# A change to a kernel

A Trainium2 kernel in raw Bass. Each change is traced through the code before it is run; then its result is given, and at the end why.

## The inputs

From the reference program:

~~~python
D_MODEL = 1024
BATCH = 1
SEQ = 4096
DEPTH = 1
CHUNK = 64
N_MIXERS = 4
HEAD_DIM = 64
W_MIX = D_MODEL
N_HEADS = W_MIX // HEAD_DIM
N_KV_HEADS = 4
KV_W = N_KV_HEADS * HEAD_DIM
SWA_WINDOW = 128
SWA_PREV_CHUNKS = SWA_WINDOW // CHUNK - 1
CHUNK_PREV = 8
REL_CLIP = 128
CONV_WIDTH = 3
N_MEM = 256
MEM_HEADS = 4
MEM_HEAD_DIM = 128
MEM_W = MEM_HEADS * MEM_HEAD_DIM
BRANCH_W = W_MIX + MEM_W
DECAY_LORA = 64
ICLR_LORA = 64
RWKV_HEADS = N_HEADS
RWKV_HEAD_DIM = HEAD_DIM
GN_EPS = 64e-5
NORM_EPS = 1e-6
NEG_INF = -1e30
P_A = 3 * W_MIX
P_B = W_MIX + 2 * KV_W
P_C = 3 * W_MIX
P_D = 3 * W_MIX + DECAY_LORA + ICLR_LORA
P_MIX = (P_A, P_B, P_C, P_D)
kernel_name = 'interleaved_chunk_causal_hybrid_trunk'
_drawn_inputs = setup_inputs
def setup_inputs(seed: int = 0) -> dict:
    key = jax.random.key(seed)
    ks = jax.random.split(key, 26)
    f32 = jnp.float32
    def nrm(k, shape, scale):
        return jax.random.normal(k, shape, f32) * scale
    n_a, n_b, n_c, n_d = _n_of(0), _n_of(1), _n_of(2), _n_of(3)
    extra = BRANCH_W + MEM_W
    return {
        'x': nrm(ks[0], (BATCH, SEQ, D_MODEL), 1.0),
        'mem': nrm(ks[1], (BATCH, N_MEM, D_MODEL), 1.0),
        'pre_norm': 1.0 + nrm(ks[2], (DEPTH, D_MODEL), 0.1),
        'post_norm': 1.0 + nrm(ks[3], (DEPTH, D_MODEL), 0.1),
        'mem_norm': 1.0 + nrm(ks[4], (DEPTH, D_MODEL), 0.1),
        'w_mem_kv': nrm(ks[5], (DEPTH, D_MODEL, 2 * MEM_W), D_MODEL ** -0.5),
        'w_out': nrm(ks[6], (DEPTH, BRANCH_W, D_MODEL), BRANCH_W ** -0.5),
        'w_in_a': nrm(ks[7], (n_a, D_MODEL, P_A + extra), D_MODEL ** -0.5),
        'conv_a': nrm(ks[8], (n_a, CONV_WIDTH, W_MIX), CONV_WIDTH ** -0.5),
        'w_in_b': nrm(ks[9], (n_b, D_MODEL, P_B + extra), D_MODEL ** -0.5),
        'sinks_b': nrm(ks[10], (n_b, N_HEADS), 1.0),
        'w_in_c': nrm(ks[11], (n_c, D_MODEL, P_C + extra), D_MODEL ** -0.5),
        'relbias_c': nrm(ks[12], (n_c, N_HEADS, 2 * REL_CLIP + 1), 0.5),
        'w_in_d': nrm(ks[13], (n_d, D_MODEL, P_D + extra), D_MODEL ** -0.5),
        'mu_d': jax.random.uniform(ks[14], (n_d, P_D), f32, 0.0, 1.0),
        'w0_d': jax.random.uniform(ks[15], (n_d, W_MIX), f32, -2.0, 4.0),
        'w2_d': nrm(ks[16], (n_d, DECAY_LORA, W_MIX), DECAY_LORA ** -0.5),
        'a0_d': nrm(ks[17], (n_d, W_MIX), 0.5),
        'a2_d': nrm(ks[18], (n_d, ICLR_LORA, W_MIX), ICLR_LORA ** -0.5),
        'kk_d': 0.85 + nrm(ks[19], (n_d, W_MIX), 0.1),
        'ka_d': 1.0 + nrm(ks[20], (n_d, W_MIX), 0.1),
        'rk_d': nrm(ks[21], (n_d, W_MIX), 0.1),
        'lnw_d': 1.0 + nrm(ks[22], (n_d, W_MIX), 0.1),
        'lnb_d': nrm(ks[23], (n_d, W_MIX), 0.02),
    }
def setup_inputs(seed=0):
    import zlib
    import numpy as np
    out = dict(_drawn_inputs(seed))
    spreads = {}
    factors = {'mem_norm': 7.083}
    for name, (base, spread) in spreads.items():
        noise = np.random.default_rng([zlib.crc32(name.encode()), seed]).standard_normal(out[name].shape)
        drawn = base * np.exp(spread * noise) if base else spread * noise
        out[name] = __import__('jax').numpy.asarray(drawn.astype(out[name].dtype))
    for name, factor in factors.items():
        out[name] = (out[name] * factor).astype(out[name].dtype)
    return out
~~~

## The kernel

This version passes the check below. Parts that the changes do not touch are left out, as marked.

~~~python
from contextlib import ExitStack
import concourse.bass as bass
from concourse import mybir
P = 128
D = 1024
SEQ = 4096
T = 512
NT = SEQ // T
SUB = T // P
KT = D // P
HK = KT // 2
CONV = 3
HALO = CONV - 1
MH = 4
HD = 128
NM = 256
MT = NM // P
BR = D + MH * HD
BT = BR // P
HALF = 512
EPS = 1e-6
SCALE = HD ** -0.5
MACROS = NT // 2
PAIRS = 20
PRODUCTS = 7
ALL_PAIRS = MACROS * PAIRS
UNITS0 = PAIRS * PRODUCTS
KINDS = ["m", "m"] + ["c", "u", "b", "g"] * 4 + ["q", "q"]
FIRST_C, FIRST_Q = 2, 18
LAST_ROWS = list(range(18, PAIRS)) + list(range(18))
R1, R5, R6, R3, R7, R2, R4, M0, M1 = range(PRODUCTS + 2)
SLOTS = 4
CHUNKS = 6
UNIT = 2 * HALF
X_AFTER = {2: 0, 3: 2, 4: 1, 5: 3}
OUT = MACROS
OUT_PAIRS = NT * SUB // 2
LAST_PAIR = ALL_PAIRS + OUT_PAIRS - 1
FIRST_ORDER = [R1, R5, R6, R3, R7, R2, R4, M0, M1]
OUT_ORDER = [R1, R5, R6, R3, M0, R7, R2, M1, R4]
OUT_STEPS = [(ALL_PAIRS + j, r) for j in range(OUT_PAIRS) for r in (OUT_ORDER if j else FIRST_ORDER)]
OUT_X_AT = {122: 0, 123: 1, 124: 3, 125: 2}
OUT_RAW_AT = 127
KV_BLOCKS = 2 * MH
KV_AT = [18 + 2 * b for b in range(KV_BLOCKS)]
HEADS = NT * MH
SCORE_AT = [34 + 79 * n // (HEADS - 1) for n in range(HEADS)]
TURN_AT = [s + 3 for s in SCORE_AT]
WEIGH_AT = [s + 4 for s in SCORE_AT]
FIRST_TWO = [(p, r) for r in range(PRODUCTS) for p in range(2)]
ORDER = FIRST_TWO + [(p, r) for p in range(2, ALL_PAIRS) for r in range(PRODUCTS)]
UNIT_OF = {}
KV_UNIT = {}
# ... lines 54 to 59 left out
FIRST_OUT = len(UNIT_OF) + len(KV_UNIT)
for _p, _r in OUT_STEPS:
    UNIT_OF[_p, _r] = len(UNIT_OF) + len(KV_UNIT)
ALL_UNITS = len(UNIT_OF) + len(KV_UNIT)
BUILT = {u: n for n, u in enumerate(sorted([u for (p, r), u in UNIT_OF.items() if p < PAIRS or p >= ALL_PAIRS]
                                           + list(KV_UNIT.values())))}
LOADS = {}
# ... lines 67 to 70 left out
PLACE, TIMES, WAS = {}, {}, {}
# ... lines 72 to 85 left out
def row_of(p):
    return p % PAIRS if p < (MACROS - 1) * PAIRS else LAST_ROWS[p % PAIRS]
def kind_of(p):
    return KINDS[row_of(p)] if p < ALL_PAIRS else "y"
def count(kinds, p):
    return sum(kind_of(n) in kinds for n in range(p))
def built_pair(p):
    return p if p < PAIRS else PAIRS + p - ALL_PAIRS
def trunk(nc, x, x_t, mem, in_gains, post_g, conv, w_in, w_kv, w_conv, w_mem, out):
    f32 = mybir.dt.float32
    f32r = mybir.dt.float32r
    ALU = mybir.AluOpType
    ACT = mybir.ActivationFunctionType
    AX = mybir.AxisListType
    with ExitStack() as ctx:
        base = -(-nc.sbuf_base // 64) * 64
        KB = 1024
        def at(name, offset, shape, dt=f32):
            return nc.alloc_sbuf_tensor_at(name, [P] + list(shape), dt, offset=base + offset)
        def sem(name):
            return ctx.enter_context(nc.semaphore(name))
# ... lines 107 to 111 left out
        X_AT = 140 * KB
        x_in = at("x_in", X_AT, [2, KT, T])
        Z_AT = 172 * KB
        zb = at("zb", Z_AT, [4, HALO + T])
        M_AT = Z_AT + 4 * (HALO + T) * 4
        mix = at("mix", M_AT, [4, T])
        U_AT = M_AT + 8 * KB
# ... lines 119 to 122 left out
        Q_AT = U_AT + 8 * KB
# ... lines 124 to 126 left out
        S_AT = Q_AT + 6 * KB
        st_w = at("st_w", S_AT, [2, HALF])
        C_AT = S_AT + 4 * KB
# ... lines 130 to 168 left out
        XP = len(x_res)
        post_gain = at("post_gain", Q_AT + 2 * KB, [D])
        psum = ctx.enter_context(nc.psum_tensor("banks", [P, 8, HALF], f32))
# ... lines 172 to 182 left out
        w_split = nc.dram_tensor("w_split", [UNITS0, P, UNIT], f32, kind="Internal").ap()
        mem_kept = nc.dram_tensor("mem_kept", [NT * SUB, P, MH, P], f32, kind="Internal").ap()
        q_kept = nc.dram_tensor("q_kept", [MACROS, MH, 2, P, T], f32, kind="Internal").ap()
        m_kept = nc.dram_tensor("m_kept", [MACROS, MH, 2, P, T], f32, kind="Internal").ap()
        g_kept = nc.dram_tensor("g_kept", [NT * SUB, 2, P, HK, P], f32, kind="Internal").ap()
# ... lines 188 to 213 left out
        t_made = sem("t_made")
        hop_hi_done = sem("hop_hi_done")
        hop_lo_done = sem("hop_lo_done")
# ... lines 217 to 271 left out
        Y_OF = [Y11, Y12, Y12, Y22, Y11, Y21, Y21]
        WM_HI = [x_r[:, 0, 0:HK, :], x_r[:, 1, 0:HK, :]]
        WM_LO = [x_r[:, 0, HK:, :], x_r[:, 1, HK:, :]]
        def flat(ap):
            return ap.rearrange("p a b -> p (a b)")
        def sums_of(tile):
            return first_sq[:, tile, 0, :] if tile < 2 else acc[:]
        def diag_of(tile):
            return st if tile == 1 else acc
        def raw(p, x):
            n = PLACE[p, x]
            return raws[:, n, :] if n < CHUNKS else first_x12[:, n - CHUNKS, :]
        def raw_landed(eng, p, x):
            eng.wait_ge(raw_dma[PLACE[p, x]], 16 * TIMES[p, x])
        def raw_used(eng, p, x):
            if x in (X11, X21):
                eng.wait_ge(w_sum, sums_before(p, R7))
            else:
                eng.wait_ge(w_lo, BUILT[UNIT_OF[p, {X12: R2, X22: R4, G0: M0, G1: M1}[x]]] + 1)
        def done_with(p, r):
            if kind_of(p) != "y":
                return UNIT_OF[p, r]
            if p == ALL_PAIRS:
                return UNIT_OF[p, {R3: M0, R7: R7, R2: M0, R4: M1}[r]]
            return UNIT_OF[p, {R3: M0, R7: R7, R2: R2, R4: R4}[r]]
        def mix_free(eng, p):
            if p == ALL_PAIRS:
                eng.wait_ge(g_kept_dma, 32 * 4 * MACROS)
            else:
                eng.wait_ge(y_final, 2 * (p - ALL_PAIRS))
        def unit_source(p, r):
            if r in (R1, R2, R4, M0, M1):
                return raw(p, {R1: X11, R2: X12, R4: X22, M0: G0, M1: G1}[r])
            return sums_in(p)[:, 0 if r in (R5, R3) else 1, :]
        def sums_in(p):
            return sqt if p == 1 else st_w
        TEMP = {R3: u2[:], R7: p5[:], R2: s1[:]}
        SECOND = {R3: zb[:, 1, HALO:], R7: zb[:, 3, HALO:], R2: zb[:, 0, HALO:], R4: zb[:, 2, HALO:]}
        def temp(p, r):
            return SECOND[r] if p == 1 else TEMP[r]
        def silu_count(p, r):
            if p < 2:
                return 2 * ORDER_OF[r] - 1 + p
            return 4 * count("mg", p) + ORDER_OF[r]
        OF = {R3: 1, R7: 3, R2: 0, R4: 2}
        ORDER_OF = {R3: 1, R7: 2, R2: 3, R4: 4}
        def temp_free(eng, p, r):
            kind = kind_of(p)
            if kind in "qcy":
                eng.wait_ge({R3: c12_done, R7: c22_done, R2: c11_done}[r], p + 1)
            elif kind == "m":
                eng.wait_ge(silu_done, silu_count(p, r))
            else:
                eng.wait_ge({"u": z_done, "b": b_used, "g": gated}[kind], 4 * conv_group(p) + ORDER_OF[r])
        def sums_before(p, r):
            if p < 2:
                return 2 * min(r, 4) - 1 + p
            return 4 * built_pair(p) + min(r, 4)
        def conv_group(p):
            return (p // PAIRS) * 4 + (row_of(p) - FIRST_C) // 4
        def added_before(tile):
            return (tile - 2) * (KT - 1)
# ... lines 334 to 350 left out
        def normed_for(m, block):
            return 2 * KT * m + (("11", "12", "22", "21") if m == 0 else ("11", "21", "12", "22")).index(block) * HK + HK
        def prefetch_steps(m):
            return (41, 51, 63), (69, 79, 91)
        @block.sync
        def _(sp):
# ... lines 357 to 371 left out
            def load_x(n, m):
                tile, half = n % 2, n // 2
                src = x_t[2 * m + tile] if m < MACROS else w_conv[tile]
                sp.dma_start(x_in[:, tile, half * HK:(half + 1) * HK, :],
                             src[:, half * HK:(half + 1) * HK, :]).then_inc(x_dma[n], 16)
            def load_unit(u, kept):
                slot = u % SLOTS
                sp.wait_ge(unit_done, u - SLOTS + 1)
                sp.dma_start(flat(slots[:, slot, :, :].bitcast(f32)), w_split[kept]).then_inc(slot_dma[slot], 16)
# ... lines 381 to 391 left out
            for u in range(UNITS0):
# ... lines 393 to 396 left out
                if (p, r) == (1, R7):
                    for x in (X11, X21, X22, X12):
                        load_raw(2, x)
                if r == R1 and 1 < p < PAIRS - 1:
                    load_raw(p + 1, X11)
                    load_raw(p + 1, X21)
# ... lines 403 to 408 left out
            for n in range(SLOTS):
                sp.wait_ge(slot_kept[n], 16 * len(range(n, UNITS0, SLOTS)))
            def load_kv(b):
                if b >= 2:
                    sp.wait_ge(w_lo, UNITS0 + 2 * (b - 1))
                sp.dma_start(flat(raw_kv[b % 2]), w_kv[b]).then_inc(kv_dma[b % 2], 16)
            def load_q(n):
                t, h = divmod(n, MH)
                if n >= 2:
                    sp.wait_ge(q_lo_done, n - 1)
                sp.wait_ge(q_kept_dma, 16 * 2 * (t // 2 + 1))
                sp.dma_start(q_raw[n % 2], q_kept[t // 2, h, t % 2]).then_inc(q_dma[n % 2], 16)
            def load_m(n):
                t, h = divmod(n, MH)
                if n >= 2:
                    sp.wait_ge(mem_gated, n - 1)
                else:
                    sp.wait_ge(w_lo, UNITS0 + 2 * KV_BLOCKS)
                sp.wait_ge(m_kept_dma, 16 * 2 * (t // 2 + 1))
                sp.dma_start(m_raw[n % 2], m_kept[t // 2, h, t % 2]).then_inc(m_dma[n % 2], 16)
# ... lines 429 to 479 left out
        def _(pool):
# ... lines 481 to 489 left out
            def kept_as(kept, m, f):
                return kept[m, 2 * f:2 * f + 2].rearrange("f t p n -> p (f t) n")
# ... lines 492 to 508 left out
            def keep_gated(n):
                t, h = divmod(n, MH)
                pool.wait_ge(mem_gated, n + 1)
                pool.dma_start(mem_kept[t * SUB:(t + 1) * SUB, :, h, :].rearrange("s p n -> p s n"),
                               gated_mem[:, n % 2, :].rearrange("p (s n) -> p s n", n=P)).then_inc(mem_kept_dma[n % 2], 16)
# ... lines 514 to 523 left out
            def load_residual(n):
                if n >= XP:
                    pool.wait_ge(out_dma[n % XP], 16 * (n // XP))
                pool.dma_start(x_res[n % XP], x[n * P:(n + 1) * P, :]).then_inc(x_res_dma[n % XP], 16)
# ... lines 528 to 538 left out
            for n in range(XP):
                pool.wait_ge(out_dma[n], 16 * len(range(n, NT * SUB - 1, XP)))
        @block.scalar
        def _(act):
            def first_squares(tile, k):
                act.wait_ge(x_dma[tile + 2 * (k // HK)], 16)
                nc.scalar.activation(first_sq[:, tile, k:k + 2, :], x_in[:, tile, k:k + 2, :],
                                     ACT.Square).then_inc(first_sq_done, 1)
            def square(tile, k):
                src = x_in[:, tile % 2, k, :]
                act.wait_ge(x_dma[tile % 2 + 2 * (k // HK)], 16 * (tile // 2 + 1))
                if k == 0:
                    act.wait_ge(spread_done, tile)
                    nc.scalar.activation(acc[:], src, ACT.Square).then_inc(sq_done, 1)
                else:
                    if added_before(tile) + k > 2:
                        act.wait_ge(acc_done, added_before(tile) + k - 2)
                    nc.scalar.activation(sqt[:, k % 2, :], src, ACT.Square).then_inc(sq_done, 1)
            def root(tile, n=T):
                act.wait_ge(sums_done, tile + 1)
                if tile >= 2:
                    act.wait_ge(rs_done, tile - 1)
                nc.scalar.activation(tok_sd[:, tile % 2, 0:n // P], spread_rs[tile % 2][:, 0:n // P], ACT.Sqrt,
                                     scale=1.0 / D, bias=eps[:]).then_inc(sd_done, 1)
            def build_hi(u, src):
                slot = u % SLOTS
                if u >= SLOTS:
                    act.wait_ge(unit_done, u - SLOTS + 1)
                    if u < UNITS0:
                        act.wait_ge(slot_kept[slot], 16 * (u // SLOTS))
                nc.scalar.activation(slots[:, slot, 0, :], src, ACT.Copy).then_inc(w_hi, 1)
            def unit_hi(p, r):
                if r in (R1, R2, R4, M0, M1):
                    raw_landed(act, p, {R1: X11, R2: X12, R4: X22, M0: G0, M1: G1}[r])
                else:
                    act.wait_ge(w_sum, sums_before(p, r))
                build_hi(UNIT_OF[p, r], unit_source(p, r))
            def ahead(m, step):
                n = step + SLOTS
                if m == 0 and n < UNITS0:
                    unit_hi(*ORDER[n])
                elif m == MACROS - 1 and n >= UNITS0:
                    unit_hi(*OUT_STEPS[n - UNITS0])
                elif m == OUT and n < len(OUT_STEPS):
                    unit_hi(*OUT_STEPS[n])
            def kv_hi(b, half):
                act.wait_ge(kv_dma[b % 2], 16 * (b // 2 + 1))
                build_hi(KV_UNIT[b, half], raw_kv[b % 2][:, half, :])
            def operand_hi(m, r):
                if m:
                    act.wait_ge(unit_done, UNIT_OF[m * PAIRS - 1, r] + 1)
                if m == OUT and r in (R1, R3, R2):
                    act.wait_ge(x_dma[{R1: 0, R3: 3, R2: 2}[r]], 16 * (OUT + 1))
                elif r == R1:
                    act.wait_ge(normed, normed_for(m, "11"))
                elif r == R5:
                    act.wait_ge(t_made, 4 * m + 1)
                elif r == R6:
                    act.wait_ge(t_made, 4 * m + 2)
                elif r == R3:
                    act.wait_ge(normed, normed_for(m, "22"))
                elif r == R2:
                    act.wait_ge(normed, normed_for(m, "21"))
                elif r == R7:
                    act.wait_ge(t_made, 4 * m + 3)
                elif r == R4:
                    act.wait_ge(t_made, 4 * m + 4)
                    if m == 0:
                        act.wait_ge(w_lo, BUILT[UNIT_OF[1, R2]] + 1)
                nc.scalar.activation(hop_hi[:, r, :, :], Y_OF[r], ACT.Copy).then_inc(hop_hi_done, 1)
            def evacuate(p, r):
                m, kind, a = p // PAIRS, kind_of(p), bank_a[p % 2]
                if r in (R1, R5, R6):
                    act.wait_ge(unit_done, UNIT_OF[p, r] + 1)
                if r == R4:
                    act.wait_ge(unit_done, done_with(p, R4) + 1)
                if r == R1:
                    if p >= 2:
                        temp_free(act, p - 1, R2)
                    nc.scalar.activation(temp(p, R2), a, ACT.Copy).then_inc(s1_done, 1)
                elif r == R5:
                    if p >= 2:
                        temp_free(act, p - 1, R7)
                    nc.scalar.activation(temp(p, R7), bank_x[p == 1], ACT.Copy).then_inc(p5_done, 1)
                elif r == R6:
                    if p >= 2:
                        temp_free(act, p - 1, R3)
                    nc.scalar.activation(temp(p, R3), a, ACT.Copy).then_inc(u2_done, 1)
                elif r == R4 and kind in "qc":
                    zb_free(act, p)
                    nc.scalar.activation(zb[:, 2, HALO:], a, ACT.Copy).then_inc(copied, 1)
                elif r == R4 and kind == "y":
                    mix_free(act, p)
                    nc.scalar.activation(mix[:, OF[r], :], a, ACT.Copy).then_inc(copied, 1)
                if kind in "mg" and r in (R3, R7, R2, R4):
                    if kind == "m":
                        if r == R3:
                            if p == 1:
                                pass
                            elif row_of(p):
                                act.wait_ge(m_kept_dma, 16 * (2 * m + 1))
                            elif m:
                                act.wait_ge(g_kept_dma, 32 * 4 * m)
                    if r == R4:
                        if kind == "g" and conv_group(p):
                            act.wait_ge(gated, 4 * conv_group(p))
                        dst, src = (st[:] if kind == "g" else mix[:, OF[r], :]), a
                    else:
                        act.wait_ge({R3: c12_done, R7: c22_done, R2: c11_done}[r], p + 1)
                        src = temp(p, r)
                        dst = src if kind == "g" else mix[:, OF[r], :]
                    if p == 1:
                        dst = SECOND[r]
                    nc.scalar.activation(dst, src, ACT.Silu).then_inc(silu_done, 1)
# ... lines 653 to 665 left out
            def query(n):
                act.wait_ge(q_dma[n % 2], 16 * (n // 2 + 1))
                if n:
                    act.wait_ge(scores_done, n)
                nc.scalar.activation(q_hi[:], q_raw[n % 2], ACT.Copy).then_inc(q_hi_done, 1)
            def soften(n):
                act.wait_ge(nmax_done, n + 1)
                if n >= 2:
                    act.wait_ge(turned_done, n - 1)
                for s in range(SUB):
                    nc.scalar.activation(probs[:, n % 2, s, :], scores[:, s, :], ACT.Exp, scale=SCALE, bias=nmax[:, s:s + 1],
                                         accum_out=rsum[:, s:s + 1]).then_inc(exp_done, 1)
            def turned(n):
                act.wait_ge(turned_done, n + 1)
                if n:
                    act.wait_ge(pv_done, n)
                for a in range(MT):
                    nc.scalar.activation(pt_hi[:, a, :], probs_t[:, a, :], ACT.Copy).then_inc(pt_hi_done, 1)
            def attention(step):
                if step == SCORE_AT[0] - 1:
                    query(0)
                for n in range(HEADS):
                    if step == TURN_AT[n] + 1:
                        turned(n)
                for n in range(HEADS):
                    if step == SCORE_AT[n] + 1:
                        if n + 1 < HEADS:
                            query(n + 1)
                        soften(n)
            def memory(p, r, step):
                if 6 <= step < 6 + KT // 2:
                    for k in (2 * (step - 6), 2 * (step - 6) + 1):
                        act.wait_ge(mem_dma, 16)
                        if k == 0:
                            act.wait_ge(spread_done, NT)
                            nc.scalar.activation(acc[:, 0:NM], mem_in[:, k, :], ACT.Square).then_inc(sq_done, 1)
                        else:
                            if k > 2 or added_before(NT):
                                act.wait_ge(acc_done, added_before(NT) + max(k - 2, 0))
                            nc.scalar.activation(sqt[:, k % 2, 0:NM], mem_in[:, k, :], ACT.Square).then_inc(sq_done, 1)
                if step == 15:
                    act.wait_ge(normed, NT * KT + KT)
                    nc.scalar.activation(mem_hi[:], mem_in[:], ACT.Copy).then_inc(mem_hi_done, 1)
                if step + 1 in KV_AT:
                    for half in range(2):
                        kv_hi(KV_AT.index(step + 1), half)
            act.wait_ge(consts_set, 5)
            nc.scalar.activation(ysd[:, 0:1], eps[:], ACT.Sqrt)
            for k in range(0, KT, 2):
                first_squares(0, k)
            for k in range(0, HK, 2):
                first_squares(1, k)
            root(0)
            for k in range(HK, KT, 2):
                first_squares(1, k)
            unit_hi(0, R1)
            unit_hi(1, R1)
            operand_hi(0, R1)
            root(1)
            unit_hi(0, R5)
            unit_hi(1, R5)
            operand_hi(0, R5)
            for r in range(PRODUCTS):
                if r in (R1, R5, R6):
                    evacuate(0, r)
                    evacuate(1, r)
                if r + 2 < PRODUCTS:
                    operand_hi(0, r + 2)
                ahead(0, 2 * r)
                ahead(0, 2 * r + 1)
                if r not in (R1, R5, R6):
                    evacuate(0, r)
                    evacuate(1, r)
            for p in range(2, ALL_PAIRS):
                m, i = divmod(p, PAIRS)
                for r in range(PRODUCTS):
                    step = i * PRODUCTS + r
                    if m + 1 == MACROS:
                        if step - 1 in KV_AT:
                            keys_values(KV_AT.index(step - 1), 0)
                        if step - 2 in KV_AT and KV_AT.index(step - 2) >= MH:
                            keys_values(KV_AT.index(step - 2), 1)
                        if step == 12:
                            root(NT, NM)
                        attention(step)
                    evacuate(p, r)
                    ahead(m, step)
                    if i == PAIRS - 1 and r != R6 and (m + 1 < OUT or r != R4):
                        operand_hi(m + 1, {R1: R1, R5: R5, R3: R6, R7: R3, R2: R7, R4: R2}[r])
                    if m and step == R5:
                        operand_hi(m, R4)
                    if m + 1 < MACROS:
                        for half, (squares, sums, norms) in enumerate(prefetch_steps(m)):
                            tile = 2 * (m + 1) + half
                            if 0 <= step - squares < KT:
                                square(tile, step - squares)
                            if step == sums + 1:
                                root(tile)
                    else:
                        memory(p, r, step)
            def norm_root(n):
                p = ALL_PAIRS + n // 2
                if n == 0:
                    act.wait_ge(mem_gated, HEADS)
                if n % 2 == 0:
                    act.wait_ge(c12_done, p + 1)
                    act.wait_ge(c11_done, p + 1)
                else:
                    act.wait_ge(copied, count("qcy", p) + 1)
                    act.wait_ge(c22_full, p - ALL_PAIRS + 1)
                if n >= 2:
                    act.wait_ge(ysd_done, n - 1)
# ... lines 778 to 784 left out
            for n, (p, r) in enumerate(OUT_STEPS):
                if r == R1 and p > ALL_PAIRS:
                    norm_root(2 * (p - ALL_PAIRS) - 1)
                if r == M1:
                    norm_root(2 * (p - ALL_PAIRS))
                if r in (R1, R5, R6):
                    evacuate(p, r)
                if UNIT_OF[p, r] == done_with(p, R4) and p < LAST_PAIR:
                    evacuate(p, R4)
                ahead(OUT, n)
                if n == 0:
                    operand_hi(OUT, R2)
                if n == 2:
                    operand_hi(OUT, R4)
                if n == 3:
                    act.wait_ge(w_mem_dma[0], 16)
# ... lines 801 to 817 left out
        def _(dve):
            def add_square(tile, k, n=T):
                dve.wait_ge(sq_done, (tile - 2) * KT + k + 1)
                if k > 1:
                    dve.wait_ge(acc_done, added_before(tile) + k - 1)
                nc.vector.tensor_tensor(acc[:, 0:n], sqt[:, k % 2, 0:n], acc[:, 0:n], ALU.add).then_inc(acc_done, 1)
            def inverse(tile, n=T):
                dve.wait_ge(sd_done, tile + 1)
                if tile >= 2:
                    dve.wait_ge(diag_done, SUB * (tile - 1))
                rs = tok_rs[:, tile % 2, :]
                nc.vector.reciprocal(rs[:, 0:n // P], tok_sd[:, tile % 2, 0:n // P]).then_inc(rs_done, 1)
                dve.wait_ge(rs_done, tile + 1)
                for c in range(n // P):
                    nc.vector.tensor_scalar(diag_of(tile)[:, c * P:(c + 1) * P], ident[:], rs[:, c:c + 1], None,
                                            ALU.mult).then_inc(diag_done, 1)
            def norm(tile, k):
                dve.wait_ge(spread_done, tile + 1)
                row = x_in[:, tile % 2, k, :]
                nc.vector.scalar_tensor_tensor(out=row, in0=row, scalar=gains[:, 0, k:k + 1], in1=spread_rs[tile % 2],
                                               op0=ALU.mult, op1=ALU.mult).then_inc(normed, 1)
            def token_sum(m, n):
                if n == 0:
                    if m < OUT:
                        dve.wait_ge(normed, normed_for(m, "12"))
                    else:
                        dve.wait_ge(x_dma[0], 16 * (OUT + 1))
                        dve.wait_ge(x_dma[1], 16 * (OUT + 1))
                    dst, a, b = Y12, Y12, Y11
                elif n == 1:
                    if m < OUT:
                        dve.wait_ge(normed, normed_for(m, "22"))
                    else:
                        dve.wait_ge(x_dma[3], 16 * (OUT + 1))
                    dve.wait_ge(hop_lo_done, m * PRODUCTS + R5 + 1)
                    dst, a, b = Y12, Y22, Y12
                elif n == 2:
                    dve.wait_ge(t_made, 4 * m + 2)
                    dst, a, b = Y11, Y12, Y11
                else:
                    dve.wait_ge(hop_lo_done, m * PRODUCTS + R2 + 1)
                    dst, a, b = Y21, Y21, Y12
                nc.vector.tensor_tensor(dst, a, b, ALU.subtract).then_inc(t_made, 1)
            def operand_lo(m, r):
                dve.wait_ge(hop_hi_done, m * PRODUCTS + r + 1)
                nc.vector.tensor_tensor(hop_lo[:, r, :, :], Y_OF[r], hop_hi[:, r, :, :].bitcast(f32),
                                        ALU.subtract).then_inc(hop_lo_done, 1)
            def weight_sum(p, r):
                st = sums_in(p)
                if r == R5:
                    raw_landed(dve, p, X21)
                    raw_landed(dve, p, X22)
                    if p >= 2:
                        dve.wait_ge(w_lo, BUILT[UNIT_OF[PAIRS - 1 if p == ALL_PAIRS else p - 1, R3]] + 1)
                    args = st[:, 0, :], raw(p, X21), raw(p, X22), ALU.add
                elif r == R6:
                    raw_landed(dve, p, X11)
                    dve.wait_ge(w_sum, sums_before(p, R5))
                    args = st[:, 1, :], st[:, 0, :], raw(p, X11), ALU.subtract
                elif r == R3:
                    raw_landed(dve, p, X12)
                    dve.wait_ge(w_lo, BUILT[UNIT_OF[p, R5]] + 1)
                    dve.wait_ge(w_sum, sums_before(p, R6))
                    args = st[:, 0, :], raw(p, X12), st[:, 1, :], ALU.subtract
                else:
                    dve.wait_ge(w_lo, BUILT[UNIT_OF[p, R6]] + 1)
                    args = st[:, 1, :], raw(p, X11), raw(p, X21), ALU.subtract
                nc.vector.tensor_tensor(*args).then_inc(w_sum, 1)
            def split_lo(u, src):
                dve.wait_ge(w_hi, BUILT[u] + 1)
                slot = u % SLOTS
                nc.vector.tensor_tensor(slots[:, slot, 1, :], src, slots[:, slot, 0, :].bitcast(f32),
                                        ALU.subtract).then_inc(w_lo, 1)
            def build(p, r):
                if r + 1 in (R5, R6, R3, R7):
                    weight_sum(p, r + 1)
                split_lo(UNIT_OF[p, r], unit_source(p, r))
            def ahead(m, step):
                n = step + SLOTS
                if m == 0 and n < UNITS0:
                    build(*ORDER[n])
                elif m == MACROS - 1 and n >= UNITS0:
                    build(*OUT_STEPS[n - UNITS0])
                elif m == OUT and n < len(OUT_STEPS):
                    build(*OUT_STEPS[n])
            def kv_lo(b, half):
                split_lo(KV_UNIT[b, half], raw_kv[b % 2][:, half, :])
            def keys_values(b):
                dve.wait_ge(kv_hi_done, b + 1)
                if b < MH:
                    nc.vector.tensor_tensor(k_lo[:, b, :], kv_out, k_hi[:, b, :].bitcast(f32),
                                            ALU.subtract).then_inc(kv_lo_done, 1)
                else:
                    cols = slice((b - MH) * HD, (b - MH + 1) * HD)
                    nc.vector.tensor_tensor(v_lo[:, :, cols], v_turned.rearrange("p (a d) -> p a d", a=MT),
                                            v_hi[:, :, cols].bitcast(f32), ALU.subtract).then_inc(kv_lo_done, 1)
            def add(p, r):
                kind = kind_of(p)
                dve.wait_ge(unit_done, done_with(p, r) + 1)
                if r == R3:
                    dve.wait_ge(u2_done, p + 1)
                    src, done = bank_x[p == 1], c12_done
                elif r == R7:
                    dve.wait_ge(p5_done, p + 1)
                    src, done = bank_a[p % 2], c22_done
                else:
                    dve.wait_ge(s1_done, p + 1)
                    src, done = bank_b[p == 1], c11_done
                dst = temp(p, r)
                if kind in "qc":
                    if r == R3:
                        zb_free(dve, p)
                    dst = zb[:, OF[r], HALO:]
                if kind == "y":
                    if r in (R3, R7):
                        mix_free(dve, p)
                    dst = mix[:, OF[r], :]
                nc.vector.tensor_tensor(dst, src, temp(p, r), ALU.add).then_inc(done, 1)
            def use(p, r):
                kind, n, group = kind_of(p), OF[r], conv_group(p)
# ... lines 938 to 958 left out
            def convolve(p, n):
# ... lines 960 to 983 left out
                nc.vector.scalar_tensor_tensor(out=dst, in0=z[:, 1:1 + T], scalar=w[:, 1:2], in1=dst,
                                               op0=ALU.mult, op1=ALU.add).then_inc(tap1_done, 1)
                dve.wait_ge(tap1_done, k + 1)
                dve.wait_ge(halo_in, k + 1)
                nc.vector.scalar_tensor_tensor(out=dst, in0=z[:, 0:T], scalar=w[:, 0:1], in1=dst,
                                               op0=ALU.mult, op1=ALU.add).then_inc(tap0_done, 1)
            def query(n):
                dve.wait_ge(q_hi_done, n + 1)
                nc.vector.tensor_tensor(q_lo[:], q_raw[n % 2], q_hi[:].bitcast(f32), ALU.subtract).then_inc(q_lo_done, 1)
            def row_maxima(n):
                dve.wait_ge(scores_done, n + 1)
                if n:
                    dve.wait_ge(exp_done, n * SUB)
                nc.vector.tensor_reduce(rmax[:], scores, AX.X, ALU.max).then_inc(rmax_done, 1)
                dve.wait_ge(rmax_done, n + 1)
                nc.vector.tensor_scalar(nmax[:], rmax[:], -SCALE, None, ALU.mult).then_inc(nmax_done, 1)
            def soften(n):
                dve.wait_ge(exp_done, (n + 1) * SUB)
                nc.vector.reciprocal(rinv[:], rsum[:]).then_inc(rinv_done, 1)
                dve.wait_ge(rinv_done, n + 1)
                for s in range(SUB):
                    row = probs[:, n % 2, s, :]
                    nc.vector.tensor_scalar(row, row, rinv[:, s:s + 1], None, ALU.mult).then_inc(probs_done, 1)
            def turned(n):
                for a in range(MT):
                    dve.wait_ge(pt_hi_done, MT * n + a + 1)
                    nc.vector.tensor_tensor(pt_lo[:, a, :], probs_t[:, a, :], pt_hi[:, a, :].bitcast(f32),
                                            ALU.subtract).then_inc(pt_lo_done, 1)
            def gate(n):
                dve.wait_ge(pv_done, n + 1)
                dve.wait_ge(m_dma[n % 2], 16 * (n // 2 + 1))
                if n >= 2:
                    dve.wait_ge(mem_kept_dma[n % 2], 16 * (n // 2))
                nc.vector.tensor_tensor(gated_mem[:, n % 2, :], mem_o, m_raw[n % 2], ALU.mult).then_inc(mem_gated, 1)
# ... lines 1018 to 1032 left out
                        soften(n)
            def memory(p, r, step):
                if 7 <= step < 7 + KT // 2:
                    for k in (2 * (step - 7), 2 * (step - 7) + 1):
                        if k == 0:
                            continue
                        dve.wait_ge(sq_done, (NT - 2) * KT + k + 1)
                        if k > 1:
                            dve.wait_ge(acc_done, added_before(NT) + k - 1)
                        nc.vector.tensor_tensor(acc[:, 0:NM], sqt[:, k % 2, 0:NM], acc[:, 0:NM],
                                                ALU.add).then_inc(acc_done, 1)
                if 13 <= step < 15:
                    dve.wait_ge(spread_done, NT + 1)
                    for k in range(HK * (step - 13), HK * (step - 13) + HK):
                        row = mem_in[:, k, :]
                        nc.vector.scalar_tensor_tensor(out=row, in0=row, scalar=gains[:, 1, k:k + 1], in1=spread_rs[NT % 2][:, 0:NM],
                                                       op0=ALU.mult, op1=ALU.mult).then_inc(normed, 1)
                if step == 16:
                    dve.wait_ge(mem_hi_done, 1)
                    nc.vector.tensor_tensor(mem_lo[:], mem_in[:], mem_hi[:].bitcast(f32),
                                            ALU.subtract).then_inc(mem_lo_done, 1)
                if step + 1 in KV_AT:
                    for half in range(2):
                        kv_lo(KV_AT.index(step + 1), half)
            dve.wait_ge(small_dma, 32)
            dve.wait_ge(consts_set, 5)
            def add_first(tile, n):
                sums = first_sq[:, tile, 0:2, :]
                if n < HK:
                    dve.wait_ge(first_sq_done, tile * HK + n + 1)
                if n > 1:
                    dve.wait_ge(first_added, tile * HK + n - 1)
                if n < HK:
                    nc.vector.tensor_tensor(sums, sums, first_sq[:, tile, 2 * n:2 * n + 2, :], ALU.add).then_inc(first_added, 1)
                else:
                    nc.vector.tensor_tensor(sums[:, 0, :], sums[:, 0, :], sums[:, 1, :], ALU.add).then_inc(first_added, 1)
            def sum_first_two(r):
                weight_sum(0, r)
                weight_sum(1, r)
            def split_first(r):
                split_lo(UNIT_OF[0, r], unit_source(0, r))
                split_lo(UNIT_OF[1, r], unit_source(1, r))
            for n in range(1, HK + 1):
                add_first(0, n)
            inverse(0)
            add_first(1, 1)
            for k in range(HK):
                norm(0, k)
            for n in range(2, HK + 1):
                add_first(1, n)
            split_first(R1)
            inverse(1)
            operand_lo(0, R1)
            for k in range(HK):
                norm(1, k)
            token_sum(0, 0)
            sum_first_two(R5)
            for k in range(HK, KT):
                norm(1, k)
            operand_lo(0, R5)
            split_first(R5)
            for r in range(PRODUCTS):
                if r + 2 == R6:
                    token_sum(0, 1)
                if r + 2 == R7:
                    token_sum(0, 2)
                if r + 2 == R2:
                    for k in range(HK, KT):
                        norm(0, k)
                if r + 2 == R4:
                    token_sum(0, 3)
                if r + 2 < R2:
                    sum_first_two(r + 2)
                if r + 2 < PRODUCTS:
                    operand_lo(0, r + 2)
                    split_first(r + 2)
                else:
                    ahead(0, 2 * r)
                    ahead(0, 2 * r + 1)
                if r in (R3, R7, R2):
                    add(0, r)
                    add(1, r)
            for p in range(2, ALL_PAIRS):
                m, i = divmod(p, PAIRS)
                kind = kind_of(p)
                for r in range(PRODUCTS):
                    step = i * PRODUCTS + r
                    if m + 1 == MACROS:
                        if step - 1 in KV_AT and KV_AT.index(step - 1) < MH:
                            keys_values(KV_AT.index(step - 1))
                        if step - 2 in KV_AT and KV_AT.index(step - 2) >= MH:
                            keys_values(KV_AT.index(step - 2))
                        if step == 12:
                            inverse(NT, NM)
                        attention(step)
                    if r in (R3, R7, R2):
                        add(p, r)
                    if r == R1 and p and kind_of(p - 1) == "g":
                        use(p - 1, R4)
                    if kind in "ub":
                        if r in (R3, R7, R2, R4):
                            use(p, r)
                    if kind == "g" and r in (R7, R2, R4):
                        use(p, {R7: R3, R2: R7, R4: R2}[r])
                    if kind == "u" and r == R4:
                        convolve(p, 0)
                    if kind == "b" and r in (R1, R5, R6):
                        convolve(p, r - R1 + 1)
                    ahead(m, step)
                    if i == PAIRS - 1:
                        if r in (R5, R6, R7, R2, R4):
                            operand_lo(m + 1, {R5: R1, R6: R5, R7: R6, R2: R3, R4: R7}[r])
                        if r in (R6, R3):
                            token_sum(m + 1, {R6: 1, R3: 2}[r])
                    if m and step == R1:
                        operand_lo(m, R2)
                        token_sum(m, 3)
                    if m and step == R5:
                        operand_lo(m, R4)
                    if m + 1 < MACROS:
                        for half, (squares, sums, norms) in enumerate(prefetch_steps(m)):
# ... lines 1154 to 1158 left out
                            if 0 <= step - norms < KT:
                                norm(tile, step - norms)
                        if step == 99:
                            token_sum(m + 1, 0)
                    elif step == 130:
                        token_sum(OUT, 0)
                    if m + 1 == MACROS:
                        memory(p, r, step)
            def finish(n):
# ... lines 1168 to 1177 left out
                dve.wait_ge(y_scaled, n + 1)
                nc.vector.tensor_tensor(row, y, row, ALU.add).then_inc(y_final, 1)
            for n, (p, r) in enumerate(OUT_STEPS):
                j = p - ALL_PAIRS
# ... lines 1182 to 1187 left out
                for output in (R3, R7, R2):
                    if UNIT_OF[p, r] == done_with(p, output):
                        add(p, output)
                if r == M1:
                    dve.wait_ge(unit_done, UNIT_OF[p, M1] + 1)
                    dve.wait_ge(c22_done, p + 1)
                    nc.vector.tensor_tensor(mix[:, 3, :], bank_m[p % 2], mix[:, 3, :], ALU.add).then_inc(c22_full, 1)
                if n == 1:
                    operand_lo(OUT, R2)
                    token_sum(OUT, 3)
                if n == 3:
                    operand_lo(OUT, R4)
                ahead(OUT, n)
                if n in (4, 5):
                    half = n - 4
# ... lines 1203 to 1208 left out
            dve.wait_ge(ysq_done, n + 1)
            nc.vector.tensor_scalar(y_bias[:], ysq[:, 1, 0:1], 1.0 / D, EPS, ALU.mult, ALU.add).then_inc(bias_done, 1)
            nc.vector.tensor_tensor(mix[:, 3, :], mix[:, 3, :], post_gain[:, HALF:], ALU.mult).then_inc(y_gained, 1)
            dve.wait_ge(ysq_done, n + 2)
# ... lines 1213 to 1217 left out
            for half in range(2):
                part = row[:, half * HALF:(half + 1) * HALF]
                dve.wait_ge(y_gained, 2)
                nc.vector.scalar_tensor_tensor(out=part, in0=mix[:, 2 + half, :], scalar=yrs[:, 1:2], in1=part,
                                               op0=ALU.mult, op1=ALU.add).then_inc(y_final, 1)
        @block.tensor
        def _(pe):
            def product(dst, left, right, first, last):
                (a, b), (c, d) = left, right
                nc.tensor.matmul(dst, a, c, start=first, stop=False, skip_group_check=True)
                nc.tensor.matmul(dst, a, d, start=False, stop=False, skip_group_check=True)
                return nc.tensor.matmul(dst, b, c, start=False, stop=last, skip_group_check=True)
            def sum_columns(tile, n=T):
                for c in range(n // P):
                    op = nc.tensor.matmul(spread_rs[tile % 2][:, c:c + 1], sums_of(tile)[:, c * P:(c + 1) * P], ones[:, 0:1],
                                          start=True, stop=True)
                op.then_inc(sums_done, 1)
            def sum_first(tile):
                pe.wait_ge(first_added, (tile + 1) * HK)
                sum_columns(tile)
            def sum_tokens(tile, n=T):
                pe.wait_ge(acc_done, added_before(tile + 1))
                pe.wait_ge(normed, 2 * KT * (tile // 2))
                sum_columns(tile, n)
            def spread(tile, n=T):
                pe.wait_ge(diag_done, SUB * tile + n // P)
                nc.tensor.matmul(spread_rs[tile % 2][:, 0:n], ones[:], diag_of(tile)[:, 0:n], start=True,
                                 stop=True).then_inc(spread_done, 1)
            def unit(u):
                return slots[:, u % SLOTS, 0, :], slots[:, u % SLOTS, 1, :]
            def unit_ready(u):
                if u in BUILT:
                    pe.wait_ge(w_lo, BUILT[u] + 1)
                else:
                    pe.wait_ge(slot_dma[u % SLOTS], 16 * LOADS[u])
            def bank_read(p):
                kind = kind_of(p)
                if kind in "qcy":
                    pe.wait_ge(copied, count("qcy", p) + 1)
                elif kind in "mg":
                    pe.wait_ge(silu_done, silu_count(p, R4))
                else:
                    pe.wait_ge(z_done if kind == "u" else b_used, 4 * (conv_group(p) + 1))
            def multiply(p, r):
# ... lines 1262 to 1267 left out
                if i == 0:
                    pe.wait_ge(hop_lo_done, m * PRODUCTS + r + 1)
                if r == R1 and p >= 2:
                    bank_read(p - 2)
                elif r == R5 and p >= 2:
                    pe.wait_ge(c12_done, p)
                elif r == R6:
                    pe.wait_ge(s1_done, p + 1)
                elif r == R3:
# ... lines 1277 to 1281 left out
                elif r == R4:
                    pe.wait_ge(c22_done, p + 1)
                starts = (R1, R5) if p > ALL_PAIRS else (R1, R5, R2)
                for k in range(HK):
                    w = [a[:, k * P:(k + 1) * P] for a in unit(u)]
# ... lines 1287 to 1303 left out
            def turn_values(b):
                pe.wait_ge(v_copied, b - MH + 1)
                if b > MH:
                    pe.wait_ge(kv_lo_done, b)
                for a in range(MT):
                    op = nc.tensor.transpose(v_turned[:, a * HD:(a + 1) * HD], v_t[:, a * P:(a + 1) * P], ident[:])
                op.then_inc(v_turned_done, 1)
            def score(n):
                h = n % MH
                pe.wait_ge(q_lo_done, n + 1)
                if n:
                    pe.wait_ge(exp_done, n * SUB)
                else:
                    pe.wait_ge(kv_lo_done, KV_BLOCKS)
                keys = [a[:, h, :] for a in (k_hi, k_lo)]
                for s in range(SUB):
                    op = product(scores[:, s, :], [a[:, s * P:(s + 1) * P] for a in (q_hi, q_lo)], keys, True, True)
                op.then_inc(scores_done, 1)
            def turn(n):
                pe.wait_ge(probs_done, (n + 1) * SUB)
                if n:
                    pe.wait_ge(mem_gated, n)
                for s in range(SUB):
                    for a in range(MT):
                        op = nc.tensor.transpose(probs_t[:, a, s * P:(s + 1) * P], probs[:, n % 2, s, a * P:(a + 1) * P], ident[:])
                op.then_inc(turned_done, 1)
            def weigh(n):
                h = n % MH
                for a in range(MT):
                    pe.wait_ge(pt_lo_done, MT * n + a + 1)
                    values = [u[:, a, h * HD:(h + 1) * HD] for u in (v_hi, v_lo)]
                    op = product(mem_o, values, [u[:, a, :] for u in (pt_hi, pt_lo)], a == 0, a == MT - 1)
                op.then_inc(pv_done, 1)
            def add_memory(p, r):
                unit_ready(UNIT_OF[p, r])
                first = p == ALL_PAIRS
                if r == M0:
                    outputs = [(1, bank_x[0], False), (0, bank_b[0], not first)]
                    pe.wait_ge(c11_done, p)
                else:
# ... lines 1344 to 1362 left out
            spread(1)
            for p, r in FIRST_TWO:
                multiply(p, r)
            for p in range(2, ALL_PAIRS):
# ... lines 1367 to 1398 left out
def kernel(**inputs):
# ... lines 1400 to 1406 left out
    def columns(w, col):
        return w[:, col:col + P].reshape(2, HK, P, P).transpose(2, 0, 1, 3).reshape(P, 2, HALF)
    def pair(col):
        first, second = columns(w_in, col), columns(w_in, col + P)
        return np.stack([first[:, 0], second[:, 0], second[:, 1], first[:, 1]])
# ... lines 1412 to 1429 left out
    for name, a in ins.items():
        arrays[f"in_{name}"] = np.ascontiguousarray(a)
        args.append(nc.dram_tensor(f"in_{name}", list(a.shape), mybir.dt.from_np(a.dtype), kind="ExternalInput").ap())
    out = nc.dram_tensor("out_x", [SEQ, D], mybir.dt.float32, kind="ExternalOutput").ap()
# ... lines 1434 to 1437 left out
~~~

## The check

Each version is built for the chip and then run in the instruction-level simulator with its race detector on. The run must end, and the outputs must be finite and agree with the reference within bounds. A version can fail by a data race, a semaphore race, a deadlock, NaN or inf, wrong values, a read of memory that it has not written, or a refusal by the build. The simulator fills memory that was never written with NaN and refuses most reads of bytes that still belong to an earlier tile.

## Change 1, to the kernel above

~~~diff
--- before.py
+++ after.py
@@ -709,6 +709,12 @@
                 if step + 1 in KV_AT:
                     for half in range(2):
                         kv_hi(KV_AT.index(step + 1), half)
+            def both_hi(r):
+                unit_hi(0, r)
+                unit_hi(1, r)
+            def evacuate_both(r):
+                evacuate(0, r)
+                evacuate(1, r)
             act.wait_ge(consts_set, 5)
             nc.scalar.activation(ysd[:, 0:1], eps[:], ACT.Sqrt)
             for k in range(0, KT, 2):
@@ -722,20 +728,27 @@
             unit_hi(1, R1)
             operand_hi(0, R1)
             root(1)
-            unit_hi(0, R5)
-            unit_hi(1, R5)
             operand_hi(0, R5)
-            for r in range(PRODUCTS):
-                if r in (R1, R5, R6):
-                    evacuate(0, r)
-                    evacuate(1, r)
-                if r + 2 < PRODUCTS:
-                    operand_hi(0, r + 2)
-                ahead(0, 2 * r)
-                ahead(0, 2 * r + 1)
-                if r not in (R1, R5, R6):
-                    evacuate(0, r)
-                    evacuate(1, r)
+            both_hi(R5)
+            evacuate_both(R1)
+            operand_hi(0, R3)
+            operand_hi(0, R6)
+            both_hi(R6)
+            operand_hi(0, R7)
+            evacuate_both(R5)
+            both_hi(R3)
+            operand_hi(0, R2)
+            evacuate_both(R6)
+            both_hi(R7)
+            both_hi(R2)
+            operand_hi(0, R4)
+            evacuate_both(R3)
+            both_hi(R4)
+            evacuate_both(R7)
+            for n in range(4):
+                unit_hi(*ORDER[len(FIRST_TWO) + n])
+            evacuate_both(R2)
+            evacuate_both(R4)
             for p in range(2, ALL_PAIRS):
                 m, i = divmod(p, PAIRS)
                 for r in range(PRODUCTS):
@@ -1069,6 +1082,9 @@
             def sum_first_two(r):
                 weight_sum(0, r)
                 weight_sum(1, r)
+            def add_first_two(r):
+                add(0, r)
+                add(1, r)
             def split_first(r):
                 split_lo(UNIT_OF[0, r], unit_source(0, r))
                 split_lo(UNIT_OF[1, r], unit_source(1, r))
@@ -1091,27 +1107,31 @@
                 norm(1, k)
             operand_lo(0, R5)
             split_first(R5)
-            for r in range(PRODUCTS):
-                if r + 2 == R6:
-                    token_sum(0, 1)
-                if r + 2 == R7:
-                    token_sum(0, 2)
-                if r + 2 == R2:
-                    for k in range(HK, KT):
-                        norm(0, k)
-                if r + 2 == R4:
-                    token_sum(0, 3)
-                if r + 2 < R2:
-                    sum_first_two(r + 2)
-                if r + 2 < PRODUCTS:
-                    operand_lo(0, r + 2)
-                    split_first(r + 2)
-                else:
-                    ahead(0, 2 * r)
-                    ahead(0, 2 * r + 1)
-                if r in (R3, R7, R2):
-                    add(0, r)
-                    add(1, r)
+            token_sum(0, 1)
+            sum_first_two(R6)
+            token_sum(0, 2)
+            operand_lo(0, R6)
+            split_first(R6)
+            sum_first_two(R3)
+            operand_lo(0, R3)
+            split_first(R3)
+            for k in range(HK, KT):
+                norm(0, k)
+            sum_first_two(R7)
+            operand_lo(0, R7)
+            split_first(R7)
+            operand_lo(0, R2)
+            token_sum(0, 3)
+            split_first(R2)
+            add_first_two(R3)
+            add_first_two(R7)
+            operand_lo(0, R4)
+            split_first(R4)
+            build(*ORDER[len(FIRST_TWO)])
+            build(*ORDER[len(FIRST_TWO) + 1])
+            add_first_two(R2)
+            build(*ORDER[len(FIRST_TWO) + 2])
+            build(*ORDER[len(FIRST_TWO) + 3])
             for p in range(2, ALL_PAIRS):
                 m, i = divmod(p, PAIRS)
                 kind = kind_of(p)
~~~

### Trace

1. The diff, hunk by hunk.
 - ACT: adds helpers `both_hi` and `evacuate_both`, with no instruction of their own.
 - ACT start-up: `operand_hi(0, R5)` moves before the R5 weights. The loop becomes a flat list whose operand order is R1, R5, R3, R6, R7, R2, R4. It touches `slots`, `hop_hi`, the temps, `mix`, `hop_hi_done`, `w_hi`, `s1_done`, `p5_done`, `u2_done` and `silu_done`.
 - DVE: adds helper `add_first_two`.
 - DVE start-up: the loop becomes a flat list. `token_sum(0, 2)`, `token_sum(0, 3)` and the second half of `norm(0, k)` move earlier, and so do the R7 adds, now ahead of R4's low part and split. It touches `x_in`, `hop_lo`, `slots`, the sums, the temps, `t_made`, `normed`, `hop_lo_done`, `w_sum`, `w_lo` and `c12_done`/`c22_done`/`c11_done`.

2. Weight units on ACT. Is the order still the one `BUILT` counts? ACT calls R1, R5, R6, R3, R7, R2, R4, each for pairs 0 and 1, then `ORDER[14]` to `ORDER[17]`, which are (2,R1), (2,R5), (2,R6), (2,R3). That matches `FIRST_TWO` followed by `ORDER`. DVE splits R1, R5, R6, R3, R7, R2, R4 and the same four builds. The loop at p=2 starts at step 14, so `ahead` continues at n = 14 + 4 = 18. Nothing is skipped or doubled, and `w_hi`, `w_lo` and `w_sum` keep their meaning.

3. Slot waits, with the numbering of `ORDER` (the lines filling `UNIT_OF` are left out). `build_hi` waits `unit_done >= u - 3`. For u=4 (R6, pair 0) this is 1, and `evacuate_both(R1)` has already asked for 2. For u=10, 11 (R2) it is 7 and 8, the R3 products. Those need R3 weights and `hop_lo_done` 4, and their temps come from evacuations issued before. For u=17 it is 14, product (1,R4). That needs `c22_done` from `add_first_two(R7)`, which DVE issues before the extra builds. No cycle shows in the printed waits; part of `multiply` is left out.

4. Moved token sums. `token_sum(0, 2)` writes Y11 from Y12 and Y11 and waits `t_made >= 2`. Could it overwrite Y11 while ACT still reads it for R1's high part? `operand_lo(0, R1)` on DVE waited `hop_hi_done >= 1`, which is that ACT read, and `token_sum(0, 1)` waited `hop_lo_done >= 2`, after DVE's own read. Closed. `operand_hi(0, R7)` waits `t_made >= 3`, which is this sum.

5. Moved norms and `token_sum(0, 3)`. `normed_for(0, "21")` is 3*4 + 4 = 16, and the four late norms bring `normed` from 12 to 16. `operand_hi(0, R2)` waits 16. `token_sum(0, 3)` waits `hop_lo_done >= 6`, which is R2's low part. R4's high part waits `t_made >= 4` and the `w_lo` count of (1, R2). DVE splits R2 without needing R4's operand. Closed.

6. The operand order is the remaining change. The counting line is `dve.wait_ge(hop_hi_done, m * PRODUCTS + r + 1)`, with R1=0, R5=1, R6=2, R3=3, R7=4, R2=5, R4=6. The increment is `.then_inc(hop_hi_done, 1)` on the activation that writes `hop_hi[:, r, :, :]`. So the wait for r is right only if r is among ACT's first r + 1 operands. The new ACT order gives:
 - count 1: R1
 - count 2: R5
 - count 3: R3
 - count 4: R6
 - count 5: R7
 - count 6: R2
 - count 7: R4
 
 DVE order is R1, R5, R6, R3, R7, R2, R4. `operand_lo(0, R6)` waits for 3, and 3 is R3's write. `operand_lo(0, R3)` waits for 4, at which both are written, so only R6 is exposed.

7. Does anything else order DVE's read of `hop_hi[:, R6]` behind ACT's write? Before that read DVE issues `token_sum(0, 1)`, `sum_first_two(R6)` and `token_sum(0, 2)`. Their waits are on `normed`, `hop_lo_done`, `raw_dma`, `w_sum` and `t_made`; none is an increment that ACT makes after R6's high part. ACT's `operand_hi(0, R6)` waits only `t_made >= 2`, from DVE's `token_sum(0, 1)`, and nothing makes it wait for DVE's read. The pair is unordered in both directions.

8. Can it be met in practice? ACT issues `evacuate_both(R1)` before `operand_hi(0, R3)`, so it waits for the R1 products, while DVE can go on to the wait at 3. R3's operand waits only `normed >= 12`, given by eight norms of tile 1 and four of tile 0, all done by then. When R3's activation ends, the count reaches 3 and DVE may start its `tensor_tensor` on the R6 slice. ACT's next instruction is the activation writing that slice, HK*T elements per partition. The Trainium skill states that engines run in parallel and are ordered only by semaphores, so the read meets bytes not yet written or being written.

9. Does the opposite case hide it, with DVE late? If DVE is slow, ACT may finish R6 first and values could be right, but still no semaphore that DVE waited on covers that write. An ordering check finds the pair on either schedule. With DVE early, the slice could also be stale or NaN, as a consequence of the same access; the allocation lines of `hop_hi` are left out, so its earlier content is not known.

10. Remaining evacuations. `silu_done` increments come as R3, R7, R2, R4 for pair 0 then pair 1, matching `2 * ORDER_OF[r] - 1 + p`. The adds run R3, R7, R2, so `c12_done`, `c22_done` and `c11_done` rise for pair 0 then 1. `evacuate_both(R6)` precedes `add_first_two(R3)`, so `u2_done` is available. Closed.

11. Weighing. Weights, slots, token sums and adds keep their order. The one fault is the swap of `operand_hi(0, R3)` and `operand_hi(0, R6)` against a count that assumes R6 is third: DVE's read of `hop_hi[:, R6]` is released by R3's increment and is unordered with ACT's write on every schedule. The forecast is a data race on that SBUF slice, with NaN or an unwritten read as the less likely first report. A semaphore race is less fitting, since one ordered engine supplies the increments.

Verdict before the run: it fails with a data race (chance of passing: 3 in 100).

### Result

The version failed with a data race.

~~~text
RaceCondition: Single-core race (core 0)
WRITE(hop_hi_49) without proper synchronization with prior op READ(hop_hi_49) which is DVE instruction #44, but this WRITE is only synchronized with DVE instructions through #40.
Prior Instruction I-5608 : DVE TensorTensor wait:S[hop_hi_done]>=3 out=[dt.float32r@hop_lo_50_set+4096:[[14336, 128], [1, 2048]]] in=[dt.float32@x_in_54_set+4096:[[8192, 128], [1, 2048]], dt.float32@hop_hi_49_set+4096:[[14336, 128], [1, 2048]]] op=AluOpType.subtract  update:S[hop_lo_done]++1
Current Instruction I-2306 : ACT Activation wait:S[t_made]>=2 out=[dt.float32r@hop_hi_49_set+4096:[[14336, 128], [1, 2048]]] in=[dt.float32@x_in_54_set+4096:[[8192, 128], [1, 2048]], 0, 1, 0] func=ActivationFunctionType.Copy  update:S[hop_hi_done]++1
~~~

## Trying a fix

Step 6 found this: `hop_hi_done` 3 is published by R3. DVE instruction #44, I-5608, waits for 3 and reads R6; I-2306, waiting `t_made` 2, is ACT's unordered R6 write. ACT must publish R6 third, matching every printed count.

~~~diff
--- before.py
+++ after.py
@@ -732,6 +732,6 @@
             both_hi(R5)
             evacuate_both(R1)
+            operand_hi(0, R6)
             operand_hi(0, R3)
-            operand_hi(0, R6)
             both_hi(R6)
             operand_hi(0, R7)
~~~

Count 3 now follows R6's write and count 4 follows R3's, so both DVE reads are covered. ACT now waits for `t_made` 2 before R3, but `token_sum(0, 1)` needs only R5's low part and finished norms, so no cycle arises. The moved norms, sums and adds keep their printed waits. A second fault behind the first, in the left-out parts of `multiply` or aliased storage, is the remaining risk. Chance of passing: 90 in 100.

The patched version passed the check.

The run confirms that restoring ACT's order R6 then R3 cures the fault in the simulator; the patched version was not run on a chip. It tests no other hunk alone. R3's high part loses its place ahead of the `t_made` 2 wait.

"ACT must publish R6 third" is too strong: with R3 third, a wait of 4 in `operand_lo(0, R6)` would also cover. "needs only" omits `split_first(R5)`, ahead of `token_sum(0, 1)` on DVE; ACT's `both_hi(R5)`, issued before R6's operand, feeds it, so the conclusion stands.

## Why change 1 failed

The deciding rule, from the code, is that a counted wait on `hop_hi_done` covers an operand's write only if that write's increment is among those counted. With a wait of r + 1 for each operand r, ACT has to issue the operands with r ascending. The old loop kept that order through `operand_hi(0, r + 2)` with r ascending.

A chip could be harmed too, if VectorE reads early: a low part taken from an unwritten high part no longer sums with it to the operand.

The trace in hindsight. Steps 6 and 7 decided it: the count list puts R3 third, and the `t_made` wait is what ties ScalarE's R6 write to VectorE there.

Step 8's "all done by then" is sure only once VectorE stands at the wait for 3, past `token_sum(0, 1)` and its `normed` wait. The R1 products that ScalarE waits for do not give it, and ScalarE's own `normed` wait orders the norms for R3. Step 9's "on either schedule" is likely but not run; the failing run shows the read met first.

Step 3 leaned on the partly omitted `multiply` and passed over the `slot_kept` wait in `build_hi`, whose increments are in left-out lines. The patched version, which differs from the failing one by the swapped lines alone, settles its deadlock doubt and bears out, in the simulator, the orders that steps 4, 5 and 10 call closed.

To carry over. When reordering writes that share one counting semaphore, list the new issue order on the producing engine and check that the write each consumer needs is among those that its wait value counts, not just that the count is reached.
